# A change to a kernel

A Trainium2 kernel in Tile. Each change is traced through the code before it is run; then its result is given, and at the end why.

## The inputs

From the reference program:

~~~python
D_MODEL = 1024
BATCH = 1
SEQ = 128
DEPTH = 2
DEC_BATCH = 1
DEC_SEQ = 512
PAST_LEN = 128
GRID_W = 64
POOL_WINDOWS = (2, 4, 8, 16)
POOL_GROUPS = 4
POOL_CH = D_MODEL // 16
POOL_WIDTH = POOL_GROUPS * POOL_CH
FNET_HEADS = 4
FNET_CH = D_MODEL // 16
FNET_WIDTH = FNET_HEADS * FNET_CH
ATTN_HEADS = 4
QK_DIM = D_MODEL // 16
V_DIM = 2 * QK_DIM
Q_WIDTH = ATTN_HEADS * 2 * QK_DIM
ATTN_WIDTH = ATTN_HEADS * V_DIM
IN_WIDTH = POOL_WIDTH + FNET_WIDTH + 2 * Q_WIDTH + ATTN_WIDTH
MIX_WIDTH = POOL_WIDTH + FNET_WIDTH + ATTN_WIDTH
IN_SPLITS = (POOL_WIDTH, POOL_WIDTH + FNET_WIDTH, POOL_WIDTH + FNET_WIDTH + Q_WIDTH, POOL_WIDTH + FNET_WIDTH + 2 * Q_WIDTH)
D_FF = 2816
N_MOD = 9
ROPE_BASE = 10000.0
ROPE_AXIS_DIM = QK_DIM // 2
Q_BLOCK = 128
ATTN_SCALE = QK_DIM ** -0.5
EPS = 1e-6
kernel_name = 'hybrid_pool_fourier_diffattn_prefix_step'
_drawn_inputs = setup_inputs
def setup_inputs(seed: int = 0) -> dict:
    key = jax.random.key(seed)
    ks = jax.random.split(key, 25)
    def nrm(i, shape, s):
        return jax.random.normal(ks[i], shape, jnp.float32) * s
    return {
        'x_prompt': nrm(0, (BATCH, SEQ, D_MODEL), 1.0),
        'x_sample': nrm(1, (DEC_BATCH, DEC_SEQ, D_MODEL), 1.0),
        'cache_k': nrm(2, (DEC_BATCH, DEPTH, PAST_LEN, ATTN_HEADS, 2 * QK_DIM), 1.0),
        'cache_v': nrm(3, (DEC_BATCH, DEPTH, PAST_LEN, ATTN_HEADS, V_DIM), 1.0),
        'c': nrm(4, (DEC_BATCH, D_MODEL), 1.0),
        'c_ctx': nrm(5, (D_MODEL,), 1.0),
        'norm_g': 1.0 + nrm(6, (DEPTH, 3, D_MODEL), 0.1),
        'ada_w': nrm(7, (DEPTH, D_MODEL, N_MOD * D_MODEL), 0.5 * D_MODEL ** -0.5),
        'ada_b': nrm(8, (DEPTH, N_MOD * D_MODEL), 0.02),
        'ffn1_wi': nrm(9, (DEPTH, D_MODEL, 2 * D_FF), D_MODEL ** -0.5),
        'ffn1_wo': nrm(10, (DEPTH, D_FF, D_MODEL), D_FF ** -0.5),
        'ffn2_wi': nrm(11, (DEPTH, D_MODEL, 2 * D_FF), D_MODEL ** -0.5),
        'ffn2_wo': nrm(12, (DEPTH, D_FF, D_MODEL), D_FF ** -0.5),
        'w_in': nrm(13, (DEPTH, D_MODEL, IN_WIDTH), D_MODEL ** -0.5),
        'w_out': nrm(14, (DEPTH, MIX_WIDTH, D_MODEL), MIX_WIDTH ** -0.5),
        'q_norm_g': 1.0 + nrm(15, (DEPTH, QK_DIM), 0.1),
        'k_norm_g': 1.0 + nrm(16, (DEPTH, QK_DIM), 0.1),
        'lam_q1': nrm(17, (DEPTH, QK_DIM), 0.1),
        'lam_k1': nrm(18, (DEPTH, QK_DIM), 0.1),
        'lam_q2': nrm(19, (DEPTH, QK_DIM), 0.1),
        'lam_k2': nrm(20, (DEPTH, QK_DIM), 0.1),
        'attn_out_g': 1.0 + nrm(21, (DEPTH, V_DIM), 0.1),
        'pool_w': nrm(22, (DEPTH, POOL_GROUPS, POOL_CH, POOL_CH), POOL_CH ** -0.5),
        'pool_scale': 1.0 + nrm(23, (DEPTH, POOL_WIDTH), 0.1),
        'fnet_w': nrm(24, (DEPTH, FNET_HEADS, FNET_CH, FNET_CH), FNET_CH ** -0.5),
    }
def setup_inputs(seed=0):
    import zlib
    import numpy as np
    out = dict(_drawn_inputs(seed))
    spreads = {}
    factors = {'q_norm_g': 5.733,
     'lam_q1': 8.0,
     'lam_k1': 7.757,
     'lam_q2': 2.868,
     'lam_k2': 8.0,
     'attn_out_g': 2.683,
     'pool_scale': 2.994}
    for name, (base, spread) in spreads.items():
        noise = np.random.default_rng([zlib.crc32(name.encode()), seed]).standard_normal(out[name].shape)
        drawn = base * np.exp(spread * noise) if base else spread * noise
        out[name] = jnp.asarray(drawn.astype(out[name].dtype))
    for name, factor in factors.items():
        out[name] = (out[name] * factor).astype(out[name].dtype)
    return out
~~~

## The kernel

This version passes the check below. Parts that the changes do not touch are left out, as marked.

~~~python
import math
from collections import deque
import numpy as np
import concourse.bass as bass
import concourse.tile as tile
from concourse import mybir
from concourse.masks import make_identity
F32 = mybir.dt.float32
F32R = mybir.dt.float32r
I32 = mybir.dt.int32
AF = mybir.ActivationFunctionType
ALU = mybir.AluOpType
AX = mybir.AxisListType
D = 1024
L = 2
# ... lines 16 to 19 left out
NFF = DFF // 128
KD = D // 128
EPS = 1e-6
FFG = (4, 2, 4, 4, 4, 4)
FIRST = 4
SLOT = 2048
NSLOT = 8
USE = {
    "S2": ("B11", "D", True), "A22": ("X4", "D", False), "S5": ("B22", "C", True),
    "A11": ("X3", "C", False), "S1": ("X1", "A", True), "S7": ("X7", "A", False),
# ... lines 30 to 41 stand in the diff
)
NORM_KS = ((), (), (), ((0, 1), ()), ((2, 3), ()), ((4, 5), ()), ((6, 7), ()), ((), (0, 1)))
class Geo:
    def __init__(self, m, chunk):
# ... lines 46 to 49 left out
MIX, FFN = Geo(256, 128), Geo(320, 80)
CH = (slice(0, 64), slice(64, 128))
# ... lines 52 to 56 left out
    def __init__(self, key, units, src, prep=None, frees=(), n=512, early=False):
        self.key, self.units, self.src, self.prep, self.frees, self.n = key, units, src, prep, frees, n
        self.early, self.at = early, None
class Kernel:
    def __init__(self, tc, A):
        self.tc, self.nc, self.A = tc, tc.nc, A
    def slot(self, shape, dtype, name):
        i = self.freeslots.popleft()
        t = self.pool.tile(shape, dtype, name=name, tag=f"s{i}")
        return i, t
    def unslot(self, i):
        self.freeslots.append(i)
# ... lines 69 to 71 left out
    def psum(self, name="ps"):
        return self.pp.tile([128, 2, 512], F32, name=name, tag="ps")
    def part(self, ps, g):
        n = self.geo.n[g]
        return ps[:, 0, 512 - n :] if g == 0 else ps[:, 1, :n]
    def ffn_convs(self, f, u0):
        nc = self.nc
        out = []
        def conv(name, j, units, src, prep=None, frees=()):
# ... lines 81 to 90 left out
        for j in first:
            a = ab(j)[0]
            eng = nc.gpsimd if ("S5", j) in ON_POOL[f != (0, 0)] else nc.vector
# ... lines 94 to 97 left out
        def s6(r, eng=nc.vector):
            into(q(r[1], 0), q(r[1], 0), q(r[0], 0), ALU.subtract, eng)
        def s7(r, eng=nc.vector):
# ... lines 101 to 114 left out
        j0, ud = 0, u0 + 2 * NFF
        for name, j in ((name, j) for j in first for name in ("S1", "S7", "S6")):
            a, b = ab(j)
            if name == "S1":
                eng = nc.gpsimd if ("S1", j) in ON_POOL[f != (0, 0)] else nc.vector
# ... lines 120 to 124 left out
        for gi, gn in enumerate(FFG):
# ... lines 126 to 155 left out
        self.raws, self.rawfree, self.rawon = {}, deque(range(3)), set(range(3))
        self.ready, self.wready = {}, deque()
        self.open, self.wslots, self.now = None, 0, 0
    def w_dma(self):
        while self.loads and self.rawfree and self.loads[0] not in self.raws:
            u, i = self.loads.popleft(), self.rawfree.popleft()
            if i < 5:
                tag = f"raw{i}" if i < 3 else f"ada{4 - i}"
                raw = self.rawp.tile([128, 1024], F32, name="raw", tag=tag, bufs=1)[:]
            else:
                raw = self.scraw[:, i - 5, :]
            self.nc.sync.dma_start(
                out=raw, in_=self.A["w"][u * 131072 : u * 131072 + 131072].rearrange("(p n) -> p n", p=128)
            )
            self.raws[u] = (i, raw, self.now)
    def w_split(self, force=False):
# ... lines 172 to 185 left out
        if any(u not in self.raws for u in c.units):
# ... lines 187 to 210 left out
        src = c.src([self.raws[u][1] for u in c.units])
        nc.scalar.activation(hi, src, AF.Copy)
        nc.gpsimd.tensor_tensor(lo, src, hi.bitcast(F32), op=ALU.subtract)
# ... lines 214 to 222 left out
        if self.convs and self.convs[0].early and not self.hold:
            if all(u in self.raws and self.raws[u][2] + 2 <= self.now for u in self.convs[0].units):
                self.w_prep(self.convs[0])
        return True
    def w_prep(self, c):
        if c.prep:
            c.prep([self.raws[u][1] for u in c.units])
            c.prep, c.at = None, self.now
    def prep(self, key):
        c = next((c for c in self.convs if c.key == key), None)
        if c and all(u in self.raws for u in c.units):
# ... lines 234 to 244 stand in the diff
                assert not self.raw_busy(i)
                self.rawon.add(i)
                self.rawfree.append(i)
    def less_raws(self, ids):
        for i in ids:
            self.rawon.discard(i)
            if i in self.rawfree:
                self.rawfree.remove(i)
    def raw_busy(self, i):
        return any(r[0] == i for r in self.raws.values())
    def pump(self, cap=None, n=99):
        old = self.wcap
        self.wcap = old if cap is None else cap
        while n and self.w_split():
            n -= 1
        self.wcap = old
# ... lines 261 to 264 left out
    def w_done(self, rec):
        rec[2] += 1
        if rec[3] and rec[2] == rec[1]:
            self.wslots -= 1
            self.unslot(rec[0])
    def w_free(self, it):
        self.w_done(it[0])
    def block(self, key):
        while key not in self.ready:
            assert self.w_split(True), (key, self.convs[0].key)
# ... lines 275 to 347 stand in the diff
        elif s in (2, 8):
# ... lines 349 to 407 stand in the diff
    def mm3(self, out, w, x, start, stop):
        mm = self.nc.tensor.matmul
        mm(out, w[0], x[0], start=start, stop=False)
# ... lines 411 to 418 left out
        for _ in range(3):
# ... lines 420 to 428 left out
        for _ in range(3):
# ... lines 430 to 433 left out
    def split_store(self, hi, lo, src, scale=None):
        nc = self.nc
        if scale is None:
            nc.scalar.activation(hi, src, AF.Copy)
            nc.vector.tensor_tensor(lo, src, hi.bitcast(F32), op=ALU.subtract)
        else:
            nc.scalar.activation(hi, src, AF.Identity, scale=scale)
            nc.vector.scalar_tensor_tensor(
                out=lo, in0=src, scalar=scale, in1=hi.bitcast(F32), op0=ALU.mult, op1=ALU.subtract
            )
    def ntile(self, name, n):
# ... lines 445 to 451 stand in the diff
            self.acc_live += 1
            self.acc[g] = self.ntile("acc", self.geo.n[g])
            nc.scalar.activation(self.acc[g], xd, AF.Square)
# ... lines 455 to 461 stand in the diff
        m = self.geo.chunk
        n = self.geo.n[g] // m
        ps = self.psum("ss")
        for c in range(n):
            nc.tensor.matmul(
                ps[:m, 0, c : c + 1], self.acc[g][:, c * m : c * m + m], self.ones, start=True, stop=True,
            )
        v, y, a = (self.sp.tile([128, 4], F32, name=nm, tag=nm)[:m, :n] for nm in ("nv", "ny", "na"))
        nc.vector.tensor_scalar(
            out=v, in0=ps[:m, 0, :n], scalar1=1.0 / D, scalar2=EPS, op0=ALU.mult, op1=ALU.add
        )
        self.rsqrt(v, y, a)
        self.rtok[g] = y
        self.acc_live -= 1
# ... lines 476 to 478 left out
        ps = self.psum("bc")
# ... lines 480 to 490 left out
        for c0, c1, cond in pieces or self.geo.pieces[g]:
# ... lines 492 to 499 left out
        for c0, c1, cond in pieces or self.geo.pieces[g]:
# ... lines 501 to 511 left out
        for c0, c1, cond in pieces:
# ... lines 513 to 529 left out
            t = self.pool.tile([128, 3, 1280], F32, name="hf", tag="big16")
# ... lines 531 to 534 left out
                self.pool.tile([128, 1280], F32, name="hf", tag=f"big{i}2")[:] for i in range(2)
            ]
    def hf_ks(self, l, s, g, ks):
        for k in ks:
            t = self.hf[g][k // 4][:, k % 4 * 320 : k % 4 * 320 + 320]
            self.norm_scaled(l, s, g, k, t)
            self.norm_shift(l, s, g, k, t, t)
# ... lines 542 to 546 left out
    def x_lo(self, name, src):
        hi, lo = self.X[name]
        self.nc.vector.tensor_tensor(lo, src, hi.bitcast(F32), op=ALU.subtract)
    def hf_second(self, l, s, step):
        nc = self.nc
        if step == 0:
            self.norm_ss(1)
        elif step == 1:
            self.norm_bc(1)
            self.hf, self.X = [None, None], {}
            self.hf_tile(1)
            self.xop("B11", "H2")
            self.xop("X4", "H3")
        elif step == 2:
            self.hf_ks(l, s, 1, (0, 1))
        elif step == 3:
            self.hf_ks(l, s, 1, (2, 3))
            self.x_hi("B11", self.hf[1][0])
        elif step == 4:
            self.hf_ks(l, s, 1, (4, 5))
            self.x_lo("B11", self.hf[1][0])
        elif step == 5:
            self.hf_ks(l, s, 1, (6, 7))
    def proj(self, ps, wt, g):
        w = wt[:].rearrange("p two (k m) -> p two k m", k=KD)
        c = slice(*self.geo.half[g])
        self.now += 2
        for k in range(KD):
            self.mm3(
                self.part(ps, g), (w[:, 0, k, :], w[:, 1, k, :]), (self.hk(0, k)[:, c], self.hk(1, k)[:, c]),
                k == 0, k == KD - 1,
            )
    def cut(self, pair):
# ... lines 580 to 588 stand in the diff
                in1=self.x[:, d, c0:c1], op0=ALU.mult, op1=ALU.add,
            )
    def down_evac(self, l, s, d, g, ps, nxt):
        o, e = self.geo.half[g]
        self.x_add(l, s, d, ps, self.geo.pieces[g], o)
        if nxt is None:
            self.nc.sync.dma_start(out=self.A["yt"][d * 128 : (d + 1) * 128, o:e], in_=self.x[:, d, o:e])
        elif self.geo is MIX or g:
            self.sq_acc(g, d)
# ... lines 598 to 604 left out
    def down(self, l, s, pieces, nxt, get, free, ahead, rest=None):
        n = len(pieces)
        self.geo = MIX if nxt is not None and nxt[1] == 1 else FFN
        if self.geo is FFN:
            self.wcap = 8
        for g in (1, 0):
            pss = {}
            for d, ks in self.late(n, ahead) if g else [(d, range(n)) for d in range(KD)]:
                self.now += 1
                w = get(d)
                if d not in pss:
                    pss[d] = self.psum()
                ps = pss[d]
                for k in ks:
                    self.mm3(self.part(ps, g), w(k), pieces[k](g), k == 0, k == n - 1)
# ... lines 620 to 633 stand in the diff
                    self.pump(n=2)
                if g == 0:
                    if nxt is not None and nxt[1] == 1:
                        if d == 1:
                            self.ada_second(False)
# ... lines 639 to 645 stand in the diff
                            self.new_h()
                            self.norm_ss(1)
                        elif d == 2:
                            self.norm_bc(1)
                        elif d > 2:
                            self.norm_ks(*nxt, 1, NORM_KS[d][0], 1)
                            self.norm_ks(*nxt, 1, NORM_KS[d][1], 0)
                    elif nxt is not None:
                        self.hf_second(*nxt, d)
                    if nxt is None or nxt[1] == 1 or d < 6:
                        self.pump()
    def down_part(self, l, s, pieces, get, free=None, ds=range(KD), ahead=0):
        n = len(pieces)
        pss = {}
        for d, ks in self.late(n, ahead) if ahead else [(d, range(n)) for d in ds]:
# ... lines 661 to 665 left out
            for g in (1, 0):
                for k in ks:
                    self.mm3(self.part(ps, g), w(k), pieces[k](g), k == 0, k == n - 1)
# ... lines 669 to 672 left out
            m = 512 - self.geo.n[0]
            flat = ps[:].rearrange("p a b -> p (a b)")[:, m : m + NT]
            self.x_add(l, s, d, flat, ((0, NLAT, 0), (NLAT, NT, 1)), 0)
# ... lines 676 to 686 stand in the diff
        x0, x1 = self.X[x]
        for i, (w, v) in enumerate(((w0, x0), (w1, x0), (w0, x1))):
            for k in range(4):
# ... lines 690 to 694 left out
    def ffn(self, l, s, gate, nxt):
        nc = self.nc
        f = (l, s // 2)
        self.geo = FFN
# ... lines 699 to 701 left out
        tt, add, sub, mul = nc.vector.tensor_tensor, ALU.add, ALU.subtract, ALU.mult
# ... lines 703 to 723 left out
        def banks(p, names):
            t = self.psum()
            for i, n in enumerate(names):
                p[n] = t[:, i, :320]
        def step(p, name, now=None, pump=99):
# ... lines 729 to 761 left out
        def first():
            self.hold = True
            ps = [new(0), new(1)] + [{"j": j, "neg": True, "early": True} for j in (2, 3)]
            for p, ab in zip(ps[2:], (("y", "t"), ("acc", "sq"))):
                p["a"], p["b"] = (self.nb[n][:, :NT] for n in ab)
            def st(name, j, now=None, pump=0):
                if name == "S2":
                    banks(ps[j], "DC")
                elif name in ("S1", "S6"):
                    banks(ps[j], "A" if name == "S1" else "E")
# ... lines 772 to 780 stand in the diff
                self.norm_ss(0)
            self.prep((f, "S5", 2))
            self.prep((f, "S5", 3))
            self.x_lo("X4", self.x4)
            self.pump(n=4)
            st("S2", 2)
            self.norm_bc(0)
            self.hf_tile(0)
            b2 = self.hf[0]
# ... lines 790 to 820 left out
            Q = self.pool.tile([128, 3, 1280], F32R, name="Q", tag="big16")
# ... lines 822 to 832 left out
            pairs = av(FFG[0])
# ... lines 834 to 861 left out
            self.pump()
            st("S7", 3)
            if l == s == 0:
                self.ada_tick()
            end()
            last("S6", 3)
            self.pump()
# ... lines 869 to 904 stand in the diff
            n = len(pieces)
            per = 4 // n
            def get(d):
                _, hi, lo = self.block((f, "D", (gi, d // per)))
                o = d % per * n * 128
                return lambda k: tuple(w[:, o + k * 128 : o + k * 128 + 128] for w in (hi, lo))
            def free(d):
                if d % per == per - 1:
                    self.block_free((f, "D", (gi, d // per)))
            if gi < len(FFG) - 1:
                self.down_part(l, gate, pieces, get, free, ahead=2 if n == 4 else 3)
            else:
                if s == 0:
# ... lines 918 to 925 stand in the diff
                for v in vslots:
                    self.unslot(v)
            j0 += gn
    def mix_consts(self, l):
        nc, A = self.nc, self.A
        t = self.pool.tile([128, 2048], F32, name="mixc", tag="sc")
# ... lines 932 to 950 left out
        ps = self.psum("cwps")
# ... lines 952 to 958 left out
    def pool_windows(self, pp, inv):
        nc = self.nc
        steps = []
        def add(out, a, b, op):
            steps.append(lambda: nc.gpsimd.tensor_tensor(out(), a(), b(), op=op))
        for i in range(2):
            p = pp[i]
            bufs = {}
            def buf(n, bufs=bufs):
                if n not in bufs:
                    bufs[n] = self.tp.tile([128, PADW], F32, name="win", tag="tb")
                return bufs[n]
            src = lambda i=i: pp[i]
            lo, hi = 0, PADW
            for n, (a, b) in enumerate(((1, 0), (1, 1), (2, 2), (4, 4))[: 2 + 2 * i]):
# ... lines 974 to 979 left out
                src = lambda n=n, buf=buf: buf(n % 2)
# ... lines 981 to 991 left out
    def qk_chain(self, ps, t, i, hp, out):
        nc = self.nc
        f3 = lambda ap: ap.rearrange("p (h d) -> p h d", d=64)
        src, o3 = f3(ps), f3(out)
        sq = self.ntile("sq", 256)
# ... lines 997 to 999 left out
            t2 = self.ntile("sq", 256)
# ... lines 1001 to 1012 left out
    def qk_scale(self, i, hp, ts, ahead=2):
# ... lines 1014 to 1026 left out
        def scale():
            for t in ts:
# ... lines 1029 to 1034 left out
                self.wait.append((self.tick + ahead, hp, t, u))
        self.defer.append((self.tick + 2, scale))
    def flush(self, ps, every=False):
# ... lines 1038 to 1042 left out
        while ready():
            todo = []
            while ready() and len(todo) < (1 if self.wait[0][1] else 2):
                todo.append(self.wait.popleft()[1:])
# ... lines 1047 to 1061 left out
        for c, dst, src in ops:
            nc.scalar.activation(dst[CH[c]], src, AF.Copy)
        for c, dst, src in ops:
# ... lines 1065 to 1101 left out
        ps = self.psum("qk")
# ... lines 1103 to 1106 left out
    def v_tile(self, w, t, hp):
        ps = self.psum("v")
        self.seg_tile(ps, w, t)
        self.flush(ps, t == 1)
        assert all(e[1:3] != (hp, t) for e in self.wait), (self.tick, hp, t, [e[:3] for e in self.wait])
# ... lines 1112 to 1114 left out
    def kqv_start(self, l, hp):
        nc, A = self.nc, self.A
# ... lines 1117 to 1157 left out
    def softmax(self, n, hp, t, h, ss, sums):
# ... lines 1159 to 1163 left out
        nb = self.sp.tile([128, 2], F32, name="nb", tag="nb")
# ... lines 1165 to 1193 left out
        ps = self.psum("to")
# ... lines 1195 to 1219 left out
        junk = self.ntile("t", 128)
# ... lines 1221 to 1230 left out
        on = self.ntile("y", 256)
        nc.gpsimd.tensor_tensor(f3(on), f3(self.oS), r.unsqueeze(2).to_broadcast([128, 2, 128]), op=ALU.mult)
        self.fin.append((n, hp, t, on))
    def out_T(self, ps):
        _, hp, t, on = self.fin.popleft()
# ... lines 1236 to 1246 left out
    def mixing(self, l, nxt):
        nc, A = self.nc, self.A
# ... lines 1249 to 1251 left out
        self.wait, self.defer, self.fin, self.outs, self.tick = deque(), deque(), deque(), deque(), 0
        self.kb = [self.pool.tile([128, 2 * NT], F32R, name="kb", tag=f"big{c}2") for c in range(2)]
        self.kx = [
            self.rawp.tile([128, 1024], F32R, name="kx", tag=f"ada{i}", bufs=1) for i in range(2)
# ... lines 1256 to 1258 left out
        self.wait.append((4, 0, -1, cks[0]))
# ... lines 1260 to 1298 left out
        self.wait.append((self.tick + 1, 1, -1, cks[1]))
# ... lines 1300 to 1319 left out
        st = {}
# ... lines 1321 to 1396 left out
        def y_unit(c):
# ... lines 1398 to 1411 left out
            slot, y = self.slot([128, SLOT], F32, "y")
# ... lines 1413 to 1435 left out
        def part(ds):
# ... lines 1437 to 1456 left out
        for n in range(len(steps) + 1):
            if n < len(steps):
                hp, t, h = steps[n]
                if h == 0:
                    state[hp, t] = self.sp.tile([128, 4], F32, name="sums", tag="sums")
                sums = state[hp, t][:, 2 * h : 2 * h + 2]
# ... lines 1463 to 1497 left out
        def get(d):
            while 8 * len(its) < 6 * d + 6:
                its.append(self.w_get())
# ... lines 1501 to 1504 left out
        def free(d):
            while 8 * len(done) + 8 <= 6 * d + 6:
                done.append(self.w_free(its[len(done)]))
        self.more_raws((3, 4, 5, 6))
# ... lines 1509 to 1527 stand in the diff
                t = cp.tile(shape, F32, name=f"{nm}{l}")
# ... lines 1529 to 1535 stand in the diff
        gao = cp.tile([128, L], F32, name="gao")
        self.gao = [gao[:, l : l + 1] for l in range(L)]
        nc.sync.dma_start(out=gao[:], in_=A["gao"])
        self.lam = self.pool.tile([128, L, 4, 64], F32, name="lam", tag="big06")
        nc.sync.dma_start(out=self.lam[:], in_=A["lam"].partition_broadcast(128))
        self.lsum = cp.tile([128, L, 2], F32, name="lsum")
        self.nlams = cp.tile([128, L], F32, name="nlam")
# ... lines 1543 to 1551 left out
    def lam_exp(self, l):
# ... lines 1553 to 1555 left out
        nc.vector.scalar_tensor_tensor(
            out=self.nlams[:, l : l + 1], in0=self.lsum[:, l, 1:2], scalar=-init, in1=self.lsum[:, l, 0:1],
            op0=ALU.add, op1=ALU.subtract,
        )
        nc.vector.tensor_scalar(
            out=self.gao[l], in0=self.gao[l], scalar1=1.0 - init, scalar2=None, op0=ALU.mult
        )
# ... lines 1563 to 1667 stand in the diff
        self.stream()
# ... lines 1669 to 1681 stand in the diff
            tc.tile_pool(name="rawp", bufs=1) as self.rawp,
            tc.tile_pool(name="tp", bufs=2) as self.tp,
            tc.tile_pool(name="sp", bufs=4) as self.sp,
            tc.tile_pool(name="pp", bufs=4, space=bass.MemoryType.PSUM) as self.pp,
            tc.manual_schedule(),
        ):
            self.nb = {n: self.cp.tile([128, 768], F32, name=n) for n in ("acc", "sq", "t", "y")}
            self.nturn = dict.fromkeys(self.nb, 1)
            self.consts()
            self.start()
            for l in range(L):
                self.ffn(l, 0, 2, (l, 1))
# ... lines 1694 to 1700 stand in the diff
    f = np.float32
    a = {k: np.asarray(v) for k, v in inp.items()}
# ... lines 1703 to 1712 stand in the diff
    m["gao"] = a["attn_out_g"].T
    m["lam"] = np.stack([a["lam_q1"], a["lam_k1"], a["lam_q2"], a["lam_k2"]], 1)
    m["ck"] = a["cache_k"][0].reshape(L, 128, 512)
    m["cv"] = a["cache_v"][0].reshape(L, 128, 512)
    def swap(g):
        return g.reshape(L, 2, 2, 16)[:, :, ::-1].reshape(L, 64)
# ... lines 1719 to 1729 left out
    parts = []
    for l in range(L):
        def ffn(wi, wo):
# ... lines 1733 to 1735 left out
            j0 = 0
# ... lines 1737 to 1765 left out
    row = np.repeat(np.arange(rows, dtype=f), 64)
# ... lines 1767 to 1794 left out
def kernel(**inputs):
# ... lines 1796 to 1799 left out
    A = {}
    for name, v in arrays.items():
        A[name] = nc.dram_tensor(f"in_{name}", v.shape, F32, kind="ExternalInput").ap()
    for name, shape in _OUTS.items():
        A[name] = nc.dram_tensor(f"out_{name}", shape, F32, kind="ExternalOutput").ap()
# ... lines 1805 to 1808 left out
    yt = got["out_yt"]
# ... lines 1810 to 1814 left out
~~~

## The check

Each version is built for the chip and then run in the instruction-level simulator with its race detector on. The run must end, and the outputs must be finite and agree with the reference within bounds. A version can fail by a data race, a semaphore race, a deadlock, NaN or inf, wrong values, a read of memory that it has not written, or a refusal by the build. The simulator fills memory that was never written with NaN and refuses most reads of bytes that still belong to an earlier tile. Tile gives a tile its slot at its first write; tiles of one tag take their slots in the order in which the code first writes them, while other ready work may be reordered; a deadlock over slots is found when the kernel is built. The race detector takes semaphore waits and drains, with what follows from them, as order. Queue order serves between TensorE's matmuls and transposes, except in the row-tile case below; on another engine it does not order a compute instruction's write after an earlier compute instruction's read, whatever the distance. It also counts as data races, when nothing orders them, two engines on one PSUM bank and 32-partition quadrant, reads included; two matmuls from different row tiles of one tiling mode into one bank and quadrant; and two Pool instructions in which different Q7 cores both read or both write the same 16 partitions, the cores being counted from each operand's start partition. A wait on an engine's compute instruction covers its earlier compute instructions. Most reads of SBUF or PSUM bytes last written under another tensor's name are refused, padding included.

## Change 1, to the kernel above

~~~diff
--- before.py
+++ after.py
@@ -30,12 +30,7 @@
     "S6": ("X6", "E", True),
 }
 PADW = 672
-PLAN = {
-    2: ("", "q", "v", "q", "", "q", "", "q"),
-    4: ("q", "vq", "q", "vq", "q", "vq", "q", "q"),
-    "mix": ("Q", "vQ", "Q", "vQ", "Q", "", "", ""),
-}
-MORE = ((1, 0), (5, 0), (5, 1))
+ADA_AT = (1, 5)
 ON_POOL = (
     (("S1", 0), ("S1", 1), "X7", "X6"),
     (("S1", 0), ("S1", 1), "X6", ("S5", 2), ("S5", 3)),
@@ -234,11 +229,10 @@
             self.w_prep(c)
     def more_raws(self, ids):
         if 4 in ids:
-            assert not self.ada_raw and self.ada_half is None
-            self.ada_lent = True
+            assert not self.ada_raw and not self.ada_two
             self.ada_free.clear()
         if 5 in ids:
-            self.sc = None
+            self.sc_lent = True
             self.scraw = self.pool.tile([128, 2, 1024], F32, name="scraw", tag="sc")
         for i in ids:
             if i not in self.rawon:
@@ -275,73 +269,56 @@
         return self.ready[key]
     def block_free(self, key):
         self.w_done(self.ready.pop(key)[0])
-    def ada_dma(self):
-        l, n = self.ada_todo.popleft()
-        tag = self.ada_free.popleft()
-        raw = (self.pool if tag == "big12" else self.rawp).tile([128, 1024], F32, name="ada", tag=tag, bufs=1)
-        self.nc.sync.dma_start(out=raw[:], in_=self.A["adat"][l, n])
-        self.ada_raw.append((l, n, raw[:], tag, self.now))
     def ada_load(self):
         while self.ada_todo and self.ada_free and not self.ada_stop:
-            self.ada_dma()
-    def ada_compute(self):
-        self.ada_rest()
-        l, n, w, tag, _ = self.ada_raw.popleft()
-        self.ada_dot(l, n, w, 0)
-        self.ada_half = (l, n, w, tag)
+            l, n = self.ada_todo.popleft()
+            buf = self.ada_free.popleft()
+            src = self.A["adat"][l, n : n + 2]
+            if buf == "sc":
+                t = self.pool.tile([128, 2, 1024], F32, name="ada", tag="sc")
+                self.nc.sync.dma_start(out=t[:], in_=src.rearrange("n p k -> p n k"))
+                w = [t[:, i, :] for i in range(2)]
+            else:
+                w = []
+                for i, (pool, tag) in enumerate(((self.rawp, "ada0"), (self.pool, "big12"))):
+                    t = pool.tile([128, 1024], F32, name="ada", tag=tag, bufs=1)
+                    self.nc.sync.dma_start(out=t[:], in_=src[i])
+                    w.append(t[:])
+            self.ada_raw.append((l, n, w, buf, self.now))
+    def ada_burst(self, pairs):
+        nc = self.nc
+        units = [w for _, _, ws in pairs for w in ws]
+        parts = 4 // len(units)
+        ps = self.psum("ada")
+        n = KD // parts
+        for i in range(n):
+            for q in range(4):
+                k = q % parts * n + i
+                nc.tensor.matmul(
+                    ps[32 * q : 32 * q + 32, 0, :128], self.scP[:, k, :],
+                    units[q // parts][:, k * 128 : k * 128 + 128], start=(i == 0), stop=(i == n - 1),
+                )
+        row = self.sp.tile([128, 128], F32, name="arow", tag="arow", bufs=1)
+        nc.scalar.copy(row[:], ps[:, 0, :128])
+        self.ada_half = ([(l, n) for l, n, _ in pairs], parts, ps, row)
     def ada_rest(self):
-        if self.ada_half is not None:
-            l, n, w, tag = self.ada_half
-            self.ada_dot(l, n, w, 1)
-            self.finish_mod(l, n)
-            self.ada_done(tag)
-            self.ada_half = None
-            self.ada_load()
-    def ada_done(self, tag):
-        if tag == "ada0" or self.ada_two:
-            self.ada_free.append(tag)
-    def ada_slow(self):
-        nc = self.nc
-        if self.ada_late is None:
-            if not self.ada_raw or self.ada_raw[0][4] + 2 > self.now:
-                return
-            l, n, w, tag, _ = self.ada_raw.popleft()
-            part = self.sp.tile([128, 2, 2], F32, name="apart", tag="apart", bufs=1)
-            todo = deque()
-            for j in range(2):
-                c = slice(512 * j, 512 * j + 512)
-                for cond, out in enumerate((self.nb["yt"[j]][:, :512], w[:, c])):
-                    todo.append((out, w[:, c], self.sc[:, cond, c], part[:, j, cond : cond + 1]))
-            self.ada_late = (l, n, tag, part, todo, deque())
-        l, n, tag, part, todo, sums = self.ada_late
-        if sums:
-            out, s = sums.popleft()
-            nc.scalar.activation(out, out, AF.Identity, accum_out=s)
-        if todo:
-            out, w, c, s = todo.popleft()
-            nc.gpsimd.tensor_tensor(out, w, c, op=ALU.mult)
-            sums.append((out, s))
-        elif not sums:
-            nc.vector.tensor_tensor(self.modraw[l][:, n, :], part[:, 0, :], part[:, 1, :], op=ALU.add)
-            self.finish_mod(l, n)
-            self.ada_done(tag)
-            self.ada_late = None
-    def ada_flush(self):
-        self.ada_rest()
-        while self.ada_late is not None:
-            self.ada_slow()
-    def ada_dot(self, l, n, w, cond):
-        junk = self.tp.tile([128, PADW], F32, name="junk", tag="tb").bitcast(mybir.dt.bfloat16)[:, :1024]
-        self.nc.vector.scalar_tensor_tensor(
-            out=junk, in0=w, scalar=1.0, in1=self.sc[:, cond, :],
-            op0=ALU.mult, op1=ALU.mult, accum_out=self.modraw[l][:, n, cond : cond + 1],
-        )
-    def finish_mod(self, l, n, m=1):
+        if self.ada_half is None:
+            return
+        nc = self.nc
+        pairs, parts, ps, row = self.ada_half
+        nc.tensor.transpose(ps[:, 1, :128], row[:], self.ident[:])
+        t = ps[:, 1, :128].rearrange("p (u s c) -> p u s c", s=parts, c=32)
+        for i, (l, n) in enumerate(pairs):
+            sl = slice(n, n + 2)
+            for j in range(parts):
+                b = self.modv[l][:, sl, :] if j else self.adab[l][:, sl].unsqueeze(2).to_broadcast([128, 2, 2])
+                nc.vector.tensor_tensor(self.modv[l][:, sl, :], t[:, 2 * i : 2 * i + 2, j, :2], b, op=ALU.add)
+            self.finish_mod(l, n, 2)
+        self.ada_half = None
+    def finish_mod(self, l, n, m):
         nc = self.nc
         sl, s = slice(n, n + m), n // 8
         out = self.modv[l][:, sl, :]
-        b = self.adab[l][:, sl].unsqueeze(2).to_broadcast([128, m, 2])
-        nc.vector.tensor_tensor(out, self.modraw[l][:, sl, :], b, op=ALU.add)
         if s % 3 == 1:
             g = self.ng[l][:, s // 3, n % 8 : n % 8 + m].unsqueeze(2).to_broadcast([128, m, 2])
             nc.vector.scalar_tensor_tensor(out=out, in0=out, scalar=1.0, in1=g, op0=ALU.add, op1=ALU.mult)
@@ -349,59 +326,32 @@
             nc.vector.tensor_scalar(out=out, in0=out, scalar1=0.5, scalar2=None, op0=ALU.mult)
         self.modset.update((l, i) for i in range(n, n + m))
     def ada_second(self, on):
+        if not on:
+            self.ada_rest()
+            while "two" in [r[3] for r in self.ada_raw]:
+                self.now += 4
+                self.ada_tick()
+                self.ada_rest()
+            if "two" in self.ada_free:
+                self.ada_free.remove("two")
         self.ada_two = on
-        tags = [t for *_, t, _ in self.ada_raw] + list(self.ada_free)
-        if on and "big12" not in tags:
-            self.ada_free.append("big12")
-        if not on:
-            while "big12" in [t for *_, t, _ in self.ada_raw]:
-                self.ada_compute()
-                self.ada_flush()
-            self.ada_flush()
-            if "big12" in self.ada_free:
-                self.ada_free.remove("big12")
-    def ada_tick(self, how="v"):
-        if not self.ada_todo and not self.ada_raw and self.ada_late is None and self.ada_half is None:
-            return
+    def ada_tick(self):
         self.ada_rest()
-        if self.sc is None:
-            if not self.raw_busy(5) and not self.raw_busy(6) and 5 not in self.rawon:
-                self.sc_in()
-            return
-        if self.ada_lent and 4 not in self.rawon and not self.raw_busy(4):
-            self.ada_lent = False
-            self.ada_free.append("ada0")
-        if self.sc_raw is not None:
-            if self.sc_raw + 3 > self.now:
-                return
-            self.nc.scalar.activation(self.sc[:], self.sc[:], AF.Silu)
-            self.sc_raw = None
-        if how == "Q":
-            if self.ada_late is not None:
-                self.ada_slow()
-        elif how == "q":
-            self.ada_slow()
-        elif self.ada_raw and (self.ada_raw[0][4] + 3 <= self.now or not self.ada_free):
-            self.ada_compute()
+        if self.sc_lent and not any(i in self.rawon or self.raw_busy(i) for i in (5, 6)):
+            self.sc_lent = False
+            self.ada_free.append("sc")
+        if self.ada_two and "two" not in self.ada_free and not any(r[3] == "two" for r in self.ada_raw):
+            if 4 not in self.rawon and not self.raw_busy(4):
+                self.ada_free.append("two")
+        pairs = []
+        while self.ada_raw and len(pairs) < 2 and self.ada_raw[0][4] + 4 <= self.now:
+            l, n, w, buf, _ = self.ada_raw.popleft()
+            pairs.append((l, n, w))
+            if buf == "sc" or self.ada_two:
+                self.ada_free.append(buf)
+        if pairs:
+            self.ada_burst(pairs)
         self.ada_load()
-    def sc_in(self):
-        self.sc = self.pool.tile([128, 2, 1024], F32, name="sc", tag="sc")
-        self.nc.sync.dma_start(out=self.sc[:], in_=self.A["cc"].partition_broadcast(128))
-        self.sc_raw = self.now
-    def first_sc(self):
-        nc = self.nc
-        row = self.rawp.tile([128, 1024], F32, name="ada", tag="ada0", bufs=1)[:2]
-        nc.sync.dma_start(out=row, in_=self.A["cc"])
-        nc.scalar.activation(row, row, AF.Silu)
-        self.sc = self.pool.tile([128, 2, 1024], F32, name="sc", tag="sc")
-        for cond in range(2):
-            ps = self.psum("sc")
-            for j in range(2):
-                nc.tensor.matmul(
-                    ps[:, j, :], self.ident[:2, cond : cond + 1].to_broadcast([2, 128]),
-                    row[:, j * 512 : j * 512 + 512], start=True, stop=True,
-                )
-            nc.scalar.copy(self.sc[:, cond, :].rearrange("p (j n) -> p j n", j=2), ps[:])
     def mod(self, l, s, d, cond):
         assert (l, 8 * s + d) in self.modset, (l, s, d)
         return self.modv[l][:, 8 * s + d, cond : cond + 1]
@@ -445,7 +395,7 @@
         self.nturn[name] ^= 1
         o = 384 * self.nturn[name]
         return self.nb[name][:, o : o + n]
-    def sq_acc(self, g, d):
+    def sq_acc(self, g, d, eng=None):
         nc = self.nc
         xd = self.x[:, d, slice(*self.geo.half[g])]
         if d == 0:
@@ -455,7 +405,7 @@
         else:
             sq = self.ntile("sq", self.geo.n[g])
             nc.scalar.activation(sq, xd, AF.Square)
-            eng = nc.vector if self.geo is FFN and g == 0 and d > 4 else nc.gpsimd
+            eng = eng or (nc.vector if self.geo is FFN and g == 0 and d > 4 else nc.gpsimd)
             eng.tensor_tensor(self.acc[g], sq, self.acc[g], op=ALU.add)
     def norm_ss(self, g):
         nc = self.nc
@@ -580,9 +530,9 @@
         return lambda g: tuple(t[:, slice(*self.geo.half[g])] for t in pair)
     def x_add(self, l, s, d, ps, pieces, o):
         while (l, 8 * s + d) not in self.modset:
-            self.now += 1
-            self.ada_flush()
+            self.now += 2
             self.ada_tick()
+            self.ada_rest()
         for c0, c1, cond in pieces:
             self.nc.vector.scalar_tensor_tensor(
                 out=self.x[:, d, c0:c1], in0=ps[:, c0 - o : c1 - o], scalar=self.mod(l, s, d, cond),
@@ -620,14 +570,13 @@
                 if ks[-1] != n - 1:
                     continue
                 if g == d == 0:
-                    self.ada_flush()
+                    self.ada_rest()
                 if g == 0:
                     free(d)
                 self.down_evac(l, s, d, g, self.part(ps, g), nxt)
                 self.ada_rest()
-                if g == 1 and self.geo is MIX:
-                    for how in PLAN["mix"][d]:
-                        self.ada_tick(how)
+                if g == 1 and self.geo is MIX and d in ADA_AT:
+                    self.ada_tick()
                 if rest is not None and g == 1 and d == 2:
                     rest()
                 if g == 1 and self.geo is FFN:
@@ -639,7 +588,7 @@
                             while self.ada_raw or self.ada_todo:
                                 self.now += 2
                                 self.ada_tick()
-                            self.ada_flush()
+                            self.ada_rest()
                             self.mix_consts(nxt[0])
                             self.kqv = []
                             self.cks = [self.kqv_start(nxt[0], hp) for hp in range(2)]
@@ -676,11 +625,8 @@
             self.ada_rest()
             if free:
                 self.pump()
-                plan = PLAN[n]
-                if (l, 8 * s + KD - 1) not in self.modset:
-                    plan = ["v"] * 8
-                for how in plan[d]:
-                    self.ada_tick(how)
+                if d in ADA_AT or (l, 8 * s + KD - 1) not in self.modset:
+                    self.ada_tick()
     def prod(self, key, x, out, start):
         mm = self.nc.tensor.matmul
         _, w0, w1 = self.block(key)
@@ -772,9 +718,12 @@
                 step(ps[j], name, now, pump)
             def last(name, j):
                 st(name, j, lambda: finish(ps[j], pairs[j]))
-            st("S2", 0)
+            for j in range(2):
+                st("S2", j)
+                if self.hooks:
+                    self.hooks.pop(0)()
+                    self.pump(n=2)
             b1 = self.hf[1]
-            st("S2", 1)
             tt(self.x4, b1[1], b1[0], op=sub)
             self.x_hi("X4", self.x4)
             if self.rtok[0] is None:
@@ -869,36 +818,32 @@
             end()
             self.hold = False
             self.pump()
-            if self.ada_todo:
+            if self.ada_todo or s == 0:
                 self.less_raws((4, 5, 6))
                 self.ada_stop = False
             return pairs
         j0 = 0
         for gi, gn in enumerate(FFG):
-            if gi == len(FFG) - 1:
-                self.ada_two = s == 0
             pairs = first() if gi == 0 else None
             for j in range(FIRST if gi == 0 else j0, j0 + gn):
                 p = new(j)
                 if s and j == NFF - 2:
                     self.ada_stop = True
-                banks(p, "DA")
-                banks(p, "CE")
+                banks(p, "DC")
+                banks(p, "AE")
                 step(p, "S2")
                 end(1)
                 step(p, "S5")
                 end()
                 step(p, "A22")
-                self.ada_tick("q")
-                if l == s == 0 and (gi, j - j0) in MORE:
-                    self.ada_tick()
+                self.ada_tick()
                 step(p, "A11")
                 step(p, "S1")
-                self.ada_tick()
+                if l == s == 0:
+                    self.ada_tick()
                 step(p, "S6")
                 if pairs is None:
                     pairs = av(gn)
-                self.ada_tick("q")
                 step(p, "S7", lambda: finish(p, pairs[j - j0]))
             end()
             pieces = [self.cut(p) for p in pairs]
@@ -918,8 +863,10 @@
                     self.less_raws((3,))
                 else:
                     self.ada_second(False)
-                    self.ada_flush()
-                    assert not self.ada_raw
+                    while self.ada_raw:
+                        self.now += 4
+                        self.ada_tick()
+                    self.ada_rest()
                     if nxt is not None:
                         self.more_raws((3, 4, 5, 6))
                 self.down(l, gate, pieces, nxt, get, free, 2)
@@ -1509,19 +1456,21 @@
         self.down(l, 5, pieces, nxt, get, free, 0, rest)
     def consts(self):
         nc, A, cp = self.nc, self.A, self.cp
-        self.scT = cp.tile([128, KD, 2], F32, name="scT")
-        nc.sync.dma_start(out=self.scT[:], in_=A["ccT"])
-        nc.scalar.activation(self.scT[:], self.scT[:], AF.Silu)
+        scT = self.sp.tile([128, KD, 2], F32, name="scT", tag="scT", bufs=1)
+        nc.sync.dma_start(out=scT[:], in_=A["ccT"])
+        self.scP = cp.tile([128, KD, 32], F32, name="scP")
+        nc.gpsimd.memset(self.scP[:], 0.0)
+        nc.scalar.activation(self.scP[:, :, :2], scT[:], AF.Silu)
         self.qs = cp.tile([128, 3, 128], F32R, name="qs")
         self.ones = cp.tile([128, 2], F32, name="ones")
         nc.gpsimd.memset(self.ones[:], 1.0)
         self.ones, self.junk = self.ones[:, :1], self.ones[:, 1:]
         self.ident = cp.tile([128, 128], F32, name="ident")
         make_identity(nc, self.ident)
-        self.modraw, self.modv, self.adab, self.ng, self.psc = [], [], [], [], []
+        self.modv, self.adab, self.ng, self.psc = [], [], [], []
         for l in range(L):
             for lst, src, nm, shape in (
-                (self.modraw, None, "modraw", [128, 72, 2]), (self.modv, None, "modv", [128, 72, 2]),
+                (self.modv, None, "modv", [128, 72, 2]),
                 (self.adab, "adab", "adab", [128, 72]), (self.ng, "ng", "ng", [128, 3, KD]),
                 (self.psc, "psc", "psc", [128, 2]),
             ):
@@ -1529,7 +1478,6 @@
                 if src:
                     nc.scalar.dma_start(out=t[:], in_=A[src][l])
                 lst.append(t)
-        self.first_sc()
     def consts2(self):
         nc, A, cp = self.nc, self.A, self.cp
         self.rq = cp.tile([128, 5, 8], F32, name="rq")
@@ -1563,105 +1511,57 @@
     def start(self):
         nc, A = self.nc, self.A
         self.x = self.pool.tile([128, KD, NT], F32, name="x", tag="x")
-        ada = [self.slot([128, 2, 1024], F32, "ada") for _ in range(4)]
-        nat = [self.slot([128, 2, 1024], F32, "nat") for _ in range(4)]
-        row = self.psum("row")
-        def ada_in(j):
-            nc.sync.dma_start(out=ada[j][1][:], in_=A["adat"][0, 2 * j : 2 * j + 2].rearrange("n p k -> p n k"))
-        def nat_in(j):
-            nc.sync.dma_start(
-                out=nat[j][1][:], in_=A["nat"][2 * j : 2 * j + 2].rearrange("k p n -> p k n")
-            )
+        ada = {}
+        def ada_in(n):
+            i, t = self.slot([128, 2, 1024], F32, "ada")
+            nc.sync.dma_start(out=t[:], in_=A["adat"][0, n : n + 2].rearrange("n p k -> p n k"))
+            ada[n] = i, [t[:, j, :] for j in range(2)]
         def x_in(j):
             nc.sync.dma_start(
                 out=self.x[:, 4 * j : 4 * j + 4, :],
                 in_=A["xt"][512 * j : 512 * j + 512, :].rearrange("(d p) n -> p d n", p=128),
             )
-        ada_in(0)
-        nat_in(0)
+        def burst(d):
+            ns = (8 + d, d)
+            self.ada_burst([(0, n, ada[n][1]) for n in ns])
+            for n in ns:
+                self.unslot(ada.pop(n)[0])
         x_in(0)
-        ada_in(1)
         x_in(1)
-        nat_in(1)
-        ada_in(2)
-        nat_in(2)
-        nat_in(3)
-        ada_in(3)
-        self.consts2()
+        for d in (0, 2):
+            ada_in(8 + d)
+            ada_in(d)
+        self.w_dma()
+        for d in (4, 6):
+            ada_in(8 + d)
+            ada_in(d)
         self.more_raws((3,))
         self.w_dma()
+        self.consts2()
+        self.ada_load()
         self.geo = FFN
-        def sq(ds):
-            for d in ds:
-                for g in (1, 0):
-                    self.sq_acc(g, d)
-        def dot(k):
-            for cond in range(2):
-                self.ada_dot(0, k, ada[k // 2][1][:, k % 2, :], cond)
-            self.finish_mod(0, k)
-        def dot_slow(k):
-            w = ada[k // 2][1][:, k % 2, :]
-            t = self.pool.tile([128, 1024], F32, name="junk", tag=("big12", "big02")[k % 2])[:]
-            for cond, out in enumerate((t, w)):
-                nc.gpsimd.tensor_tensor(out, w, self.sc[:, cond, :], op=ALU.mult)
-            def sums():
-                for cond, out in enumerate((t, w)):
-                    nc.scalar.activation(
-                        out, out, AF.Identity, accum_out=self.modraw[0][:, k, cond : cond + 1]
-                    )
-            return sums
-        def row_k(k):
-            for c in range(2):
-                nc.tensor.matmul(
-                    row[:2, c, :], self.scT[:, k, :], nat[k // 2][1][:, k % 2, c * 512 : c * 512 + 512],
-                    start=(k == 0), stop=(k == KD - 1),
-                )
-        for k in range(4):
-            row_k(k)
-            dot(k)
-            sq((2 * k, 2 * k + 1))
-            if k % 2:
-                self.unslot(ada[k // 2][0])
-                self.unslot(nat[k // 2][0])
-        sums5 = dot_slow(5)
+        for d in range(KD):
+            for g in (1, 0):
+                self.sq_acc(g, d, nc.vector)
+        burst(0)
+        self.ada_rest()
         self.norm_ss(1)
-        self.norm_ss(0)
-        sums5()
-        dot(4)
-        for k in range(4, KD):
-            row_k(k)
-        srow = self.rawp.tile([128, 1024], F32, name="ada", tag="ada0", bufs=1)[:2].rearrange("p (c n) -> p c n", c=2)
-        nc.scalar.copy(srow, row[:2])
+        burst(2)
+        self.ada_rest()
         self.hf_second(0, 0, 1)
-        col = self.psum("col")
-        for d in range(KD):
-            nc.tensor.matmul(
-                col[:, 0, 2 * d : 2 * d + 2], srow[:, d // 4, (d % 4) * 128 : (d % 4) * 128 + 128],
-                self.ident[:2, :2], start=True, stop=True,
-            )
-        sums6 = dot_slow(6)
-        sums6()
-        dot(7)
-        for i in (2, 3):
-            self.unslot(nat[i][0])
-        self.unslot(ada[2][0])
-        nc.vector.tensor_copy(
-            self.modraw[0][:, 8:16, :], col[:, 0, :16].rearrange("p (d c) -> p d c", c=2)
-        )
-        self.finish_mod(0, 8, 8)
         self.wcap = 8
         self.now += 2
-        self.pump(n=4)
+        self.pump(n=1)
         self.hf_second(0, 0, 2)
+        self.hf_second(0, 0, 3)
         self.now += 2
-        self.pump(n=2)
-        self.hf_second(0, 0, 3)
-        self.finish_mod(0, 5, 2)
-        self.unslot(ada[3][0])
-        for i in range(4, 8):
-            self.now += 2
-            self.pump(n=2)
-            self.hf_second(0, 0, i)
+        self.pump(n=3)
+        self.x_lo("B11", self.hf[1][0])
+        def more(d):
+            burst(d)
+            self.ada_rest()
+            self.hf_ks(0, 0, 1, (d, d + 1))
+        self.hooks = [lambda d=d: more(d) for d in (4, 6)]
         self.lam_dots()
     def run(self):
         nc, A, tc = self.nc, self.A, self.tc
@@ -1669,13 +1569,11 @@
         self.wcap = 8
         self.freeslots = deque(range(NSLOT))
         self.acc, self.rstd, self.rtok = [None, None], [None, None], [None, None]
-        self.ada_todo = deque((0, 8 * s + d) for s in (2, 4, 3, 5, 7, 6, 8) for d in range(8))
-        self.ada_raw = deque()
+        self.ada_todo = deque((0, 8 * s + d) for s in (2, 4, 3, 5, 7, 6, 8) for d in range(0, 8, 2))
+        self.ada_raw, self.ada_half = deque(), None
         self.modset, self.acc_live = set(), 0
-        self.sc_raw = None
-        self.ada_stop = self.ada_lent = False
-        self.sc = self.ada_late = self.ada_half = None
-        self.ada_free, self.ada_two = deque(["ada0"]), False
+        self.ada_stop = self.sc_lent = self.ada_two = False
+        self.ada_free, self.hooks = deque(["sc"]), []
         with (
             tc.tile_pool(name="cp", bufs=1) as self.cp,
             tc.tile_pool(name="pool", bufs=1) as self.pool,
@@ -1694,7 +1592,7 @@
                 self.mixing(l, (l, 2))
                 if l + 1 < L:
                     self.ada_todo.extend(
-                        (l + 1, 8 * s + d) for s in (1, 0, 2, 4, 3, 5, 7, 6, 8) for d in range(8)
+                        (l + 1, 8 * s + d) for s in (1, 0, 2, 4, 3, 5, 7, 6, 8) for d in range(0, 8, 2)
                     )
                 self.ffn(l, 2, 8, (l + 1, 0) if l + 1 < L else None)
 def pack(inp):
@@ -1703,10 +1601,8 @@
     m = {}
     m["xt"] = np.concatenate([a["x_sample"][0], a["x_prompt"][0]], 0).T
     cc = np.stack([a["c"][0], a["c_ctx"]])
-    m["cc"] = cc
     m["ccT"] = cc.reshape(2, KD, 128).transpose(2, 1, 0)
-    m["adat"] = a["ada_w"].transpose(0, 2, 1).reshape(L, 72, 128, D)
-    m["nat"] = a["ada_w"][0][:, D : 2 * D].reshape(KD, 128, D)
+    m["adat"] = a["ada_w"].reshape(L, KD, 128, 72, 128).transpose(0, 3, 2, 1, 4).reshape(L, 72, 128, D)
     m["adab"] = a["ada_b"].reshape(L, 72, 128).transpose(0, 2, 1)
     m["ng"] = a["norm_g"].reshape(L, 3, KD, 128).transpose(0, 3, 1, 2)
     m["psc"] = a["pool_scale"].reshape(L, 2, 128).transpose(0, 2, 1)
~~~

### Trace

**1. The hunks in order.**
- `PLAN` and `MORE` become `ADA_AT`.
- `more_raws` now sets `sc_lent`; tag `sc` is still taken by `scraw`.
- The ada machinery moves from Vector and Pool dots to `ada_burst`: PE writes bank 0 of a `ps` tile, ACT copies to `arow`, PE transposes into bank 1, Vector adds into `modv`. Buffers are `sc`, or `two` (tags `ada0` and `big12`).
- `sq_acc` gets an engine argument.
- `x_add`, `down` and `down_part` get new ticks and rests.
- `first()` runs `hooks`. `banks` pairs change from DA/CE to DC/AE. The `less_raws` condition grows.
- `consts` gains `scP` and drops `modraw`. `start` is rewritten around 8 weight slots. `run` and `pack` follow, with `adat` in a new layout.

**2. Is the arithmetic right?** `adat` becomes (l, n, kp, k, m) from `ada_w` viewed as (l, k, kp, n, m). A unit's columns `k*128 : k*128+128` therefore hold row block k by output m, with kp on partitions. `scP[:, k, :2]` holds silu(c) at kp, because `ccT` is (kp, k, cond). Each product gives out[cond, m].
- One pair: 2 units, `parts` = 2, `n` = 4. q=0 takes unit 0 with k 0..3, q=1 unit 0 with k 4..7, q=2 and q=3 unit 1.
- Two pairs: 4 units, `parts` = 1, `n` = 8; q is the unit and k is i.

After the transpose, column 32q+c splits as (u s c) with q = u*parts+s. `t[:, 2*i : 2*i+2, j, :2]` is [128,2,2], equal to the `modv` slice. j=0 adds the bias and j=1 adds onto `modv`. The values agree with the old dot plus bias.

**3. Are the PSUM writes legal and ordered?** Outputs start at partitions 0, 32, 64 and 96 with 32 stationary columns and all 128 rows. These are column tiles of a single row tile. The Trainium skill's PSUM page says `first_mm` clears the bank only on the quadrants written, so the four interleaved groups do not clear each other. Each quadrant has all 32 rows written, since columns 2..31 of `scP` are zeros from the memset and columns 0..1 come from the Silu. The copy `ps[:, 0, :128]` thus meets no unwritten byte. The transpose goes to bank 1 after `row` is written, and each Vector add has one PSUM input. The ACT read of bank 0 and the PE write of bank 1 are in different banks. All of it is fp32, so no narrow write occurs. This closes on `32 * q : 32 * q + 32`.

**4. Can the fifth `ps` tile deadlock?** The pool has 4 buffers of two banks each, all 8 banks. A burst's tile stays live until `ada_rest`. At the next trip:
- live are at most old DC and old AE;
- `step(p, "S2")` first writes the new DC, making 3 at most;
- S5 writes C, in the same tile;
- the old pair's last reads come before S1 writes A, the first write of AE.

The old DA/CE pairing would have opened both new tiles by S5; the regrouping avoids that. At the next `ada_tick`, `ada_rest` runs first, so only one ada tile lives. The second tick for l = s = 0 follows the same rule.

**5. The same question in the down projections.** `ahead` is at most 3 in `down_part`. If `late` opens only that many unfinished tiles (its body is left out), a pending ada tile makes 4. At the first completed d, `x_add` may tick, but each tick starts by resting the old half, so still one. `ada_rest` follows each d. `down` uses `ahead` of at most 2 on g=1, and rests again at `g == d == 0`. In `first()`, the late tick is followed by `end()` before `last("S6", 3)` opens E: DC, A, E and ada are 4 at most.

**6. Do the build-time while loops end?** For l = s = 0, `start` loads (0,16) into `sc`. `x_add` for d=0..7 needs 16..23. Each loop trip adds 2 to `now`, a raw is ripe at age 4, and `ada_free` regains `sc` before `ada_load`, so each pair takes about two trips. `ada_second(False)` can reload `two` while `ada_two` is still true. With s=2, `ada_stop` was set at j = NFF-2 and nothing reloads; with s=0, todo is finite (28 pairs, then what remains of 36). The following `while self.ada_raw or self.ada_todo` ends likewise, and `ada_rest` then closes the half before mixing takes `sc`.

**7. Buffer hand-over.** `more_raws` asserts no raw is pending and clears `ada_free`. `sc` comes back only when 5 and 6 are neither in `rawon` nor busy, and `two` only when 4 is not. A buffer name is freed before `ada_burst` is called, but the new tile is written by `ada_load`, after the burst in program order, so the slot release depends on earlier instructions only. Where `ada_second(True)` stands is left out; it governed `big12` before as well. The widened `s == 0` condition makes `less_raws` run before mixing wants `sc` and `ada0`.

**8. The start.** Eight `ada_in` calls take all 8 slots. `burst(0)` and `burst(2)` each free two, and `pump(n=1)` plus `pump(n=3)` use at most four. Hook 4 frees two before `pump(n=2)`, and hook 6 does the same. Does any read precede its modulation? `hf_ks` for (0,1) and (2,3) uses 0..3 and 8..11, which the first two bursts supply. The hooks supply d, d+1, 8+d and 9+d before `hf_ks` on 4..7. `x_lo("B11", ...)` reads half 0 only, complete after step 3, and precedes S2. `x4` reads both halves after both hooks. Whether the first four conversions include S2 of j=0 is in left-out lines.

**9. Norm state.** `norm_ss(0)` left `start`, but `if self.rtok[0] is None` runs it in `first()`, before `st("S2", 2)` and the reuse of `nb["acc"]` as scratch. `psum` use there is DC0, DC1 and one more, then DC2 and `bc`: 4 at most.

**10. Single-buffer tiles and space.** `arow` has one buffer; its reader, the transpose, precedes the next copy because each tick rests first. `scT` is written once by its DMA and read by the Silu. `scP` (1024 bytes), `arow` (512) and the scoped `scT` replace two `modraw` (1152), `scT` and `apart`, a growth of a few hundred bytes; no total can be formed from the printed lines.

**11. Weighing.** No printed line gives a fault. The riskiest access is the held `ps` tile, closed by `ada_rest`. Remaining doubt lies in left-out users of removed names, in `late`, and in the conversion order at the start. The forecast is that the version passes.

Verdict before the run: it passes the check (chance of passing: 77 in 100).

### Result

The version passed the check. It also gave the right result on a Trainium2 chip.

## Why change 1 passed

A near version deadlocked:

~~~text
DeadlockException: Deadlock detected!
Tile mixc_18055 (needed by I-18056, InstDMACopy from kernel.py::884) is waiting for a slot of tag 'sc' of pool 'pool' (bufs=1); all of that tag's slots are held by scraw_13540.
If the tiles on a line above must be live at the same time, raise bufs= for their tag or give some of them another tag.
  line 1701, in kernel: with tile.TileContext(nc) as tc:
~~~

From that version to this one:

~~~diff
--- before.py
+++ after.py
@@ -819,5 +819,5 @@
             self.hold = False
             self.pump()
-            if self.ada_todo:
+            if self.ada_todo or s == 0:
                 self.less_raws((4, 5, 6))
                 self.ada_stop = False
~~~

The place where this could most easily have broken is the single slot of tag `sc`. `more_raws` puts `scraw` there for raw buffers 5 and 6, and `mix_consts` later needs the same slot for `mixc`. Only `less_raws((4, 5, 6))` takes those buffers out of the stream; otherwise `w_dma` keeps filling `self.scraw` and conversions keep reading it, past the first write of `mixc`.

The near version guarded that call with `if self.ada_todo:`. For l = 1, s = 0 the buffers have been lent again by `self.more_raws((3, 4, 5, 6))`, and the 36 pairs queued for that layer can all have been loaded. The queue is then empty and the call is skipped. Its message says `mixc_18055` waits for `sc`, held by `scraw_13540`. That this was layer 1 is likely, as the message names no layer; at l = 0, s = 0 the queue is much less likely to be empty.

`if self.ada_todo or s == 0:` returns the buffers before every mixing, whatever is left to compute. At l = 1, s = 2 no mixing follows, so skipping does no harm.

The rule, from the message, is that a tag with bufs=1 cannot serve a new tile while the old one is still to be used. Tile found the deadlock at build, so the near version gave no program. This version passed the check and gave the right result on the chip.

The trace in hindsight. Step 7 decided it: "The widened `s == 0` condition makes `less_raws` run before mixing wants `sc` and `ada0`" names the line whose absence deadlocked. It did not follow l = 1, s = 0, where the work queue can be empty, and step 11 ranked the held `ps` tile as the riskiest access instead. The passing build settles the doubts over `ps` slots, `late`, the conversion order at the start, space, and users of removed names. Steps 5, 8 and 11 rested partly on left-out lines, and step 7 on the unseen place of `ada_second(True)`.

To carry over. When a lent single-slot buffer is returned under a condition on remaining work, run the case in which that work is already finished, and check that the return still precedes the next tile of that tag.
